# A change to a kernel

A Trainium2 kernel in raw Bass. Each change is traced through the code before it is run; then its result is given, and at the end why.

## The inputs

From the reference program:

~~~python
D_MODEL = 1024
BATCH = 1
SEQ = 512
DEPTH = 1
DEC_BATCH = 1
DEC_SEQ = 32
PAST_LEN = 128
CHUNK = 64
N_HEADS = D_MODEL // 128
HEAD_DIM = 64
V_DIM = 2 * HEAD_DIM
QK_WIDTH = N_HEADS * 2 * HEAD_DIM
V_WIDTH = N_HEADS * V_DIM
ROT_DIM = HEAD_DIM // 4
ROPE_THETA = 500000.0
ATTN_SCALE = HEAD_DIM ** -0.5
Q_BLOCK = 128
POOL_WINDOWS = (2, 4, 8, 16)
N_POOL_GROUPS = 4
POOL_WIDTH = D_MODEL // 2
POOL_GROUP_DIM = POOL_WIDTH // N_POOL_GROUPS
POOL_BUF = max(POOL_WINDOWS) - 1
N_EXPERT_GROUPS = 4
EXPERTS_PER_GROUP = 4
N_EXPERTS = N_EXPERT_GROUPS * EXPERTS_PER_GROUP
EXPERT_TOP_K = 2
EXPERT_HIDDEN = D_MODEL // 2
IN_WIDTH = POOL_WIDTH + 2 * QK_WIDTH + V_WIDTH + 2 * D_MODEL
IN_SPLITS = (POOL_WIDTH, POOL_WIDTH + QK_WIDTH, POOL_WIDTH + 2 * QK_WIDTH, POOL_WIDTH + 2 * QK_WIDTH + V_WIDTH)
RMS_EPS = 1e-6
kernel_name = 'hybrid_pool_diffattn_hiermoe_stream_step'
~~~

The reference program's inputs, by name, type and shape:

~~~text
x_prompt: float32 [1, 512, 1024]
x_sample: float32 [1, 32, 1024]
cache_k: float32 [1, 1, 128, 8, 128]
cache_v: float32 [1, 1, 128, 8, 128]
state_pool: float32 [1, 1, 15, 512]
norm_mix_g: float32 [1, 1024]
w_in: float32 [1, 1024, 5632]
b_gate: float32 [1, 2048]
lambda_q1: float32 [1, 64]
lambda_k1: float32 [1, 64]
lambda_q2: float32 [1, 64]
lambda_k2: float32 [1, 64]
subln_g: float32 [1, 128]
pool_w: float32 [1, 4, 128, 128]
pool_scale: float32 [1, 512]
w_pool_branch: float32 [1, 512, 1024]
w_attn_branch: float32 [1, 1024, 1024]
w_out: float32 [1, 1024, 1024]
norm_ffn_g: float32 [1, 1024]
w_router_group: float32 [1, 1024, 4]
b_router_group: float32 [1, 4]
w_router_expert: float32 [1, 4, 1024, 4]
b_router_expert: float32 [1, 4, 4]
w_expert_gate: float32 [1, 16, 1024, 512]
w_expert_up: float32 [1, 16, 1024, 512]
w_expert_down: float32 [1, 16, 512, 1024]
final_norm_g: float32 [1024]
~~~

## The kernel

This version passes the check below. Parts that the changes do not touch are left out, as marked.

~~~python
import math
from contextlib import ExitStack
import concourse.bass as bass
import numpy as np
from concourse import mybir
F32 = mybir.dt.float32
F32R = mybir.dt.float32r
I32 = mybir.dt.int32
ALU = mybir.AluOpType
ACT = mybir.ActivationFunctionType
AX = mybir.AxisListType
P = 128
D = 1024
KD = D // P
SEQ, DEC, PAST = 512, 32, 128
TOK = SEQ + DEC
HALF = TOK // 2
NT = 5
LAST = P - DEC
HEADS, HD, CHUNK = 8, 64, 64
POOLW, NG, GD, BUF = 512, 4, 128, 15
WINDOWS = (2, 4, 8, 16)
EPS = 1e-6
SCALE = HD ** -0.5
LAM_INIT = 0.8 - 0.6 * math.exp(-0.3 * 0)
ROT, THETA = 16, 500000.0
EXPERTS, EG, EPG, HID = 16, 4, 4, 512
Q0, GATE0 = POOLW, POOLW + 3 * D
NEG = -1e30
CLAMP, BIG_SCALE, BIG_SUM = 1.5e18, 2.0 ** -70, 2.0 ** 116
TILES_PER_EXPERT = -(-TOK // P)
ROWS = TILES_PER_EXPERT * EXPERTS
NO_ROW = 2048
UW = BUF + SEQ + BUF + DEC
US = BUF + SEQ + BUF
SLOT = 1024
RA, S, RM = 4, 4, 24
C_ID, C_COS, C_SIN, C_INV, C_TRI, C_ONE = 0, 128, 288, 448, 508, 636
C_IOTA, C_VAL, C_LIST, C_STEP, C_TILE, C_NONE, C_SLOT, C_W = (
# ... lines 40 to 47 left out
    for col, f in ((C_COS, np.cos), (C_SIN, np.sin)):
# ... lines 49 to 67 left out
def build(nc, a, o):
    base0 = nc.sbuf_base
    base0 = (base0 + 63) // 64 * 64
    K = 1024
    ends = [0]
    def at(name, off, shape, dt=F32):
        n = int(np.prod(shape[1:])) * 4
        ends[0] = max(ends[0], off + n)
        return nc.alloc_sbuf_tensor_at(name, shape, dt, offset=base0 + off)
    def region(off):
        pos = [off]
        def take(name, shape, dt=F32):
            t = at(name, pos[0], shape, dt)
            pos[0] += (int(np.prod(shape[1:])) * 4 + 31) // 32 * 32
            return t
        take.pos = pos
        return take
    with ExitStack() as ctx:
        sem = lambda n: ctx.enter_context(nc.semaphore(n))
        wh = at("wh", 0, [P, S, SLOT], F32R)
        wl = at("wl", 16 * K, [P, S, SLOT], F32R)
# ... lines 89 to 115 left out
        HR = 58 * K + 64
        assert small.pos[0] <= HR, small.pos[0]
        hr = region(HR)
        qkv = hr("qkv", [P, NT, 384])
        E = [hr("E0", [P, 2, 384]), hr("E1", [P, 2, 512])]
        qh = hr("qh", [P, TOK], F32R)
        ql = hr("ql", [P, TOK], F32R)
        kh = hr("kh", [P, SEQ], F32R)
        kl = hr("kl", [P, SEQ], F32R)
        kth = hr("kth", [P, 2 * P], F32R)
        ktl = hr("ktl", [P, 2 * P], F32R)
        vh = hr("vh", [P, NT + 1, P], F32R)
        vl = hr("vl", [P, NT + 1, P], F32R)
        ath = hr("ath", [P, 4, P], F32R)
        atl = hr("atl", [P, 4, P], F32R)
        assert hr.pos[0] <= 99 * K, hr.pos[0]
        r0 = region(HR)
        sq = r0("sq", [P, 2, D])
        xn = r0("xn", [P, 2, D])
        r1 = region(HR)
        dd = r1("dd", [P, NG, TOK])
        ddh = r1("ddh", [P, NG, TOK], F32R)
        ddl = r1("ddl", [P, NG, TOK], F32R)
        B1 = r1("B1", [P, NG, UW])
        r2 = region(HR)
        mh = r2("mh", [P, KD, TOK], F32R)
# ... lines 142 to 161 left out
        hTh = at("hTh", 119 * K, [P, KD, TOK], F32R)
        hTl = at("hTl", 136 * K, [P, KD, TOK], F32R)
        mA = at("mA", 153 * K, [P, KD, TOK])
        U = at("U", 153 * K, [P, NG, UW])
# ... lines 166 to 199 left out
        ps = ctx.enter_context(nc.psum_tensor("ps", [P, 8, 512], F32))
        h2d = nc.dram_tensor("h2_rows", [TOK, D], F32, kind="Internal").ap()
        yd = nc.dram_tensor("expert_rows", [2 * TOK, D], F32, kind="Internal").ap()
# ... lines 203 to 213 left out
        acc_mm, acc_ev, rope_done, vhi_done, vlo_done, ckv_in, kv_out = (sem(n) for n in (
            "acc_mm", "acc_ev", "rope_done", "vhi_done", "vlo_done", "ckv_in", "kv_out"))
        tr_mm, tr_hi, tr_lo, sc_mm, nb_done, exp_done, am_done, ta_mm, ath_done, atl_done, av_mm, av_ev = (
            sem(n) for n in ("tr_mm", "tr_hi", "tr_lo", "sc_mm", "nb_done", "exp_done", "am_done", "ta_mm",
                             "ath_done", "atl_done", "av_mm", "av_ev"))
        an_done, at_mm, at_hi, at_lo = sem("an_done"), sem("at_mm"), sem("at_hi"), sem("at_lo")
        ab_sum, ab_hi, ab_lo, o_mm, o_ev = (sem(n) for n in (
            "ab_sum", "ab_hi", "ab_lo", "o_mm", "o_ev"))
        gb_in, h2_done, h2_mm, h2_ev, lg_mm, gd_done, ge_done, sel_done, pos_mm, hot_done, ls_mm, id_done, xg_clear = (
            sem(n) for n in ("gain_in", "h2_done", "h2_mm", "h2_ev", "lg_mm", "gd_done", "ge_done",
                             "sel_done", "pos_mm", "hot_done", "list_mm", "id_done", "xg_clear"))
        eps_done, warm_chain = sem("eps_done"), sem("warm_chain")
        cum_done, gb_mm, gb_ev, gate_done = sem("cum_done"), sem("gate_mm"), sem("gate_ev"), sem("gate_done")
        sp_go = sem("sp_go")
        m_raw = [sem(f"m_raw{i}") for i in range(RM)]
        m_hi, m_lo, m_mm, p_ch, p_go, xg_mm, xg_hi, xg_lo = (sem(n) for n in (
            "m_hi", "m_lo", "m_mm", "pool_chain", "pool_go", "xg_mm", "xg_hi", "xg_lo"))
        si_done, hid_done, hid_mm, hid_hi, hid_lo, y_ev = (sem(n) for n in (
            "silu_done", "hid_done", "hid_mm", "hid_hi", "hid_lo", "y_ev"))
        g_in = [sem(f"gather_in{i}") for i in range(2)]
        y_out = [sem(f"y_out{i}") for i in range(2)]
# ... lines 235 to 239 left out
        col = lambda t: slice(P * t, P * t + P) if t < 4 else slice(TOK - P, TOK)
        w_in = a["w_in"][0]
        def columns(w, c0, rows0, rows=4):
            return w[rows0 * P:(rows0 + rows) * P, c0:c0 + 256].rearrange("(k p) n -> p k n", p=P)
        ws, jobs = [], []
        def job(stage, i, views):
            jobs.append((stage, i, list(range(len(ws), len(ws) + len(views)))))
            ws.extend(views)
# ... lines 248 to 261 left out
        NCH = O0 + 8
        LAST_ROWS, MAP = (next(j for j, (s, i, _) in enumerate(jobs) if (s, i) == v) for v in (("last", 0), ("pl", 1)))
# ... lines 264 to 266 left out
        WH = 768
        FINAL = (0, 4, 1, 2, 3)
        HALVES = (slice(0, HD), slice(HD, P))
        GATE_BLOCKS = {0: (2,), 2: (3,), 3: (4,), 4: (5,)}
        def words(n):
            if n < H0:
                return 512 if n == jobs[MAP][2][0] else SLOT
            return WH if n < GB0 else SLOT
        def later_source(n):
            if n < AB0:
                m, q = divmod(n - GB0, 2)
                return columns(w_in, GATE0 + D + 256 * m, 4 * q)
            if n < O0:
                m, q = divmod(n - AB0, 2)
                return columns(a["w_attn_branch"][0], 256 * m, 4 * q)
            m, q = divmod(n - O0, 4)
            return a["w_out"][0][2 * P * q:2 * P * (q + 1), 512 * m:512 * (m + 1)].rearrange("(k p) n -> p k n", p=P)
        def head_source(h, k):
            return w_in[P * k:P * (k + 1), Q0:Q0 + 3 * D].rearrange(
                "p (s h c) -> p s h c", s=3, h=HEADS)[:, :, h, :]
        def arrival(n):
            return raw_in[n % RA], 16 * sum(1 for m in range(n + 1) if m % RA == n % RA and not H0 <= m < GB0)
        def raw_view(n, src):
            d = rawA[:, n % RA, 0:words(n)]
            return d.rearrange("p (k n) -> p k n", k=src.shape[1])
# ... lines 292 to 294 left out
        def split_slot(n):
            if n < O0 + S:
                return wh[:, n % S, :], wl[:, n % S, :]
            i, j = divmod(n - O0 - S, 2)
            return woh[i][:, j, :], wol[i][:, j, :]
# ... lines 300 to 306 left out
            def load(n, src):
                if n >= RA:
                    sp.wait_ge(lo_done, n - RA + 1)
                sp.dma_start(raw_view(n, src), src).then_inc(raw_in[n % RA], 16)
# ... lines 311 to 334 left out
            def load_head(n, h, q):
                sp.wait_ge(lo_done, n - RA + 1)
                sp.sem_inc(sp_go, 1)
                for k in range(2):
                    d = rawA[:, (H0 + q) % RA, 384 * k:384 * k + 384].rearrange("p (s c) -> p s c", s=3)
                    sp.dma_start(d, head_source(h, 2 * q + k)).then_inc(raw_h[(H0 + q) % RA], 16)
# ... lines 341 to 361 left out
            def head_out(g):
                sp.wait_ge(rope_done, g + 1)
                sp.sem_inc(sp_go, 1)
                for j, (dp, ds) in enumerate(((new_k, new_ks), (new_v, new_vs))):
                    c = slice(P * (j + 1), P * (j + 2))
                    sp.dma_start(dp[:, g, :].rearrange("(t p) c -> p t c", p=P), qkv[:, 0:4, c]).then_inc(kv_out, 16)
                    sp.dma_start(ds[:, g, :], qkv[LAST:P, 4, c]).then_inc(kv_out, 16)
# ... lines 369 to 380 left out
            def moe_load(slot, e, c):
                d = rawM[:, slot, :]
                if c < 8:
                    half, q = divmod(c, 4)
                    d = d.rearrange("p (k m n) -> p k m n", k=2, m=2)
                    for m in range(2):
                        src = moe_src[m][e, 2 * P * q:2 * P * (q + 1), 256 * half:256 * (half + 1)]
                        sp.dma_start(d[:, :, m, :], src.rearrange("(k p) n -> p k n", p=P)).then_inc(m_raw[slot], 16)
                else:
                    sp.dma_start(d, moe_src[2][e, P * (c - 8):P * (c - 7), :]).then_inc(m_raw[slot], 16)
# ... lines 391 to 407 left out
            def next_load(slot, e, c, n):
                sp.wait_ge(m_lo, n - RM + 1)
                sp.sem_inc(sp_go, 1)
                moe_load(slot, e, c)
# ... lines 412 to 441 left out
            def y_out_rows(t):
                dst, r = (o["y_prompt"][0, t * P:(t + 1) * P], slice(0, P)) if t < 4 else (o["y_sample"][0], slice(LAST, P))
                sp.dma_start(dst, ob[r, t, :]).then_inc(f_out, 16)
# ... lines 445 to 458 left out
        def _(pool):
            def gather(i, par, copies):
                pool.tensor_copy(idn[:, par:par + 1], idi[:, bass.ds(i, 1)]).then_inc(p_ch, 1)
                pool.wait_ge(p_ch, copies)
                pool.sem_inc(p_go, 1)
                pool.indirect_dma_start(xg[:, par, :], None, h2d[:, :],
                                        bass.IndirectOffsetOnAxis(ap=idn[:, par:par + 1], axis=0),
                                        bounds_check=TOK - 1, oob_is_err=False).then_inc(g_in[par], 16)
            def scatter(i, par):
                pool.wait_ge(y_ev, 2 * i + 3)
                pool.sem_inc(p_go, 1)
                pool.tensor_copy(ydn[:, par:par + 1], ydi[:, bass.ds(i, 1)]).then_inc(p_ch, 1)
                pool.wait_ge(p_ch, 2 * i + 4)
                pool.sem_inc(p_go, 1)
                pool.indirect_dma_start(yd[:, :], bass.IndirectOffsetOnAxis(ap=ydn[:, par:par + 1], axis=0),
                                        yb[:, par, :], None, bounds_check=2 * TOK - 1, oob_is_err=False).then_inc(y_out[par], 16)
            for t in range(NT):
                pool.wait_ge(h2_done, t + 1)
                if t < 4:
                    pool.dma_start(h2d[t * P:(t + 1) * P], hb[:, t % 2, :]).then_inc(y_out[t % 2], 16)
                else:
                    pool.dma_start(h2d[SEQ:TOK], hb[LAST:P, t % 2, :]).then_inc(y_out[t % 2], 16)
            pool.wait_ge(o_mm, NT)
            pool.memset(xg[:], 0.0).then_inc(xg_clear, 1)
# ... lines 483 to 488 left out
            def pair(ip):
                for par in range(2):
                    i = 2 * ip + par
                    pool.wait_ge(xg_mm, i + 1)
                    pool.sem_inc(p_go, 1)
                    gather(i + 2, par, 2 * i + 3)
                    scatter(i, par)
# ... lines 496 to 506 left out
        def _(act):
            def hi(n, w=None):
                if H0 <= n < GB0:
                    act.wait_ge(raw_h[n % RA], 32 * ((n - H0) // 4 + 1))
# ... lines 511 to 518 left out
                w = words(n)
                nc.scalar.activation(split_slot(n)[0][:, 0:w], rawA[:, n % RA, 0:w], ACT.Copy).then_inc(hi_done, 1)
            split = [0]
            def split_to(n):
                while split[0] <= n:
                    hi(split[0])
                    split[0] += 1
            def root(rows, t, scratch, done):
                roots[0] += 1
                nc.scalar.activation(scratch, x[rows, t, :], ACT.Square, accum_out=rsx[rows, t:t + 1]).then_inc(ach, 1)
                act.wait_ge(ach, roots[0])
                nc.scalar.activation(rsx[rows, t:t + 1], rsx[rows, t:t + 1], ACT.Sqrt, scale=1.0 / D,
                                     bias=eps[rows]).then_inc(done, 1)
            roots, every, warms = [0], slice(0, P), [0]
            def warm(function):
                warms[0] += 1
                if warms[0] > 1:
                    act.wait_ge(warm_chain, warms[0] - 1)
                nc.scalar.activation(warmed[:], eps[:], function).then_inc(warm_chain, 1)
            act.wait_ge(eps_done, 1)
            warm(ACT.Sqrt)
            for t in range(NT):
                act.wait_ge(x_in[t], 16 if t < 4 else 32)
                root(every, t, sq[:, t % 2, :], rt_done)
            for t in range(NT):
                act.wait_ge(xt_mm, t + 1)
                b, n0, c0 = 2 * (t % 4), P if t < 4 else DEC, P * t
                v = ps[:, b:b + 2, :].rearrange("p b (k n) -> p b k n", k=4)[:, :, :, P - n0:P]
                nc.scalar.activation(hTh[:, :, c0:c0 + n0].rearrange("p (b k) n -> p b k n", b=2), v,
                                     ACT.Copy).then_inc(xt_hi, 1)
                split_to(t - 1)
            act.wait_ge(st_mm, 1)
            act.wait_ge(pad_done, 1)
            nc.scalar.activation(U[:, :, BUF + SEQ:US], ps[:, 2, :].rearrange("p (g n) -> p g n", g=4)[:, :, 0:BUF],
                                 ACT.Copy).then_inc(st_ev, 1)
            act.wait_ge(lam_s, 1)
            nc.scalar.activation(lame[:], lame[:], ACT.Exp).then_inc(lam_e, 1)
            act.wait_ge(w_small, 14 * 16)
            for j, (stage, i, chunks) in enumerate(jobs):
# ... lines 558 to 567 left out
                if stage == "u":
                    n1 = SEQ - HALF
                    nc.scalar.activation(U[:, 2 * i:2 * i + 2, BUF:BUF + HALF], acc[:, :, 0, :], ACT.Copy)
                    nc.scalar.activation(U[:, 2 * i:2 * i + 2, BUF + HALF:BUF + SEQ], acc[:, :, 1, 0:n1], ACT.Copy)
                    nc.scalar.activation(U[:, 2 * i:2 * i + 2, US:UW], acc[:, :, 1, n1:HALF], ACT.Copy).then_inc(ws_act, 1)
                elif stage == "gA":
                    for c in range(2):
# ... lines 575 to 577 left out
                    if i == 1:
                        act.wait_ge(pool_done, 1)
                        nc.scalar.activation(ddh[:], dd[:], ACT.Copy).then_inc(dh_done, 1)
                elif stage == "last":
                    nc.scalar.activation(pst[96:P, :, :], ps[96:P, b:b + 2, :], ACT.Copy).then_inc(ws_act, 1)
                elif stage == "pl":
                    for c in range(2):
# ... lines 585 to 588 left out
            def hi_head(q, n, rnd, w=WH):
                sl = (H0 + q) % S
                if w == WH:
                    act.wait_ge(raw_h[sl], 32 * (rnd + 1))
                else:
                    act.wait_ge(*arrival(n))
                act.wait_ge(mm_done, n - S + 1)
                nc.scalar.activation(wh[:, sl, 0:w], rawA[:, sl, 0:w], ACT.Copy).then_inc(hi_done, 1)
            def evacuate(h):
                for t in range(NT):
                    if t < 4:
                        act.wait_ge(acc_mm, 4 * h + t + 1)
                    else:
                        act.wait_ge(mm_done, H0 + 4 * h + 4)
                    if t == 0 and not (isinstance(h, int) and h == 0):
                        act.wait_ge(kv_out, 64 * h)
                        act.wait_ge(tr_lo, 2 * h)
                        act.wait_ge(vlo_done, h)
                    nc.scalar.activation(qkv[:, t, :], ps[:, t, 0:384], ACT.Copy).then_inc(acc_ev, 1)
            def step(g, s):
                if s >= 2:
                    act.wait_ge(av_mm, NT * g + s - 1)
                    nc.scalar.activation(bsq[:], ps[:, 7, 0:P], ACT.Square, scale=BIG_SCALE,
                                         accum_out=ssb[:, s - 2, bass.ds(g, 1)])
                    nc.scalar.activation(att[:, s - 2, g, :], ps[:, 7, 0:P], ACT.Copy).then_inc(av_ev, 1)
                if 1 <= s <= NT:
                    kb = s if s < NT else 2
                    act.wait_ge(ta_mm, NT * g + s)
                    nc.scalar.activation(ath[:, 0:kb, :], ps[:, 7, 0:kb * P].rearrange("p (k n) -> p k n", k=kb),
                                         ACT.Copy).then_inc(ath_done, 1)
                if s < NT:
                    n = P * (s + 1) if s < 4 else 2 * P
                    act.wait_ge(nb_done, NT * g + s + 1)
                    if s >= 2:
                        act.wait_ge(ta_mm, NT * g + s - 1)
                    elif not (isinstance(g, int) and g == 0):
                        act.wait_ge(ta_mm, NT * g)
                    for m in range(2):
                        ins = nc.scalar.activation(E[s % 2][:, m, 0:n], ps[:, 5 + m, 0:n], ACT.Exp,
                                                   bias=nb[:, s % 2, m:m + 1], scale=SCALE,
                                                   accum_out=esum[:, s % 2, m:m + 1])
                    ins.then_inc(exp_done, 1)
            def attend(g, nxt, gate_blocks={}):
                act.wait_ge(acc_ev, NT * (g + 1))
                if not (isinstance(g, int) and g == 0):
                    act.wait_ge(av_mm, NT * g)
                act.wait_ge(ckv_in, 32 * (g + 1))
                nc.scalar.activation(vh[:, 0:NT, :], qkv[:, :, 2 * P:3 * P], ACT.Copy)
                nc.scalar.activation(vh[:, NT, :], ckv[:, 1, :], ACT.Copy).then_inc(vhi_done, 1)
                act.wait_ge(tr_mm, 2 * g + 1)
                nc.scalar.activation(qh[:, 0:SEQ], ps[:, 5, :], ACT.Copy)
                nc.scalar.activation(kh[:], ps[:, 6, :], ACT.Copy).then_inc(tr_hi, 1)
                act.wait_ge(tr_mm, 2 * g + 2)
                nc.scalar.activation(qh[:, SEQ:TOK], ps[:, 7, LAST:P], ACT.Copy)
                nc.scalar.activation(kth[:], ps[:, 7, P:3 * P], ACT.Copy).then_inc(tr_hi, 1)
                nxt(3)
                nxt(4)
                for s in range(NT):
                    for b in gate_blocks.get(s, ()):
                        gate_block(b)
                    step(g, s)
                    if s == 2:
                        nxt(5)
                    if s == 4:
                        nxt(6)
            def gate_block(b):
                if b % 2:
                    act.wait_ge(mm_done, GB0 + b + 1)
                else:
                    act.wait_ge(gb_mm, b // 2 + 1)
                nc.scalar.activation(gate[:, b, :].rearrange("p (h n) -> p h n", h=2),
                                     ps[:, 2 * (b % 2):2 * (b % 2) + 2, 0:HALF], ACT.Copy).then_inc(gb_ev, 1)
            split_to(H0 + 6)
            act.wait_ge(out_done, 32)
            evacuate(0)
            def head(h, w_next=WH):
                n = H0 + 4 * h
                if not (isinstance(h, int) and h == 1):
                    step(h - 2, NT)
                    step(h - 2, NT + 1)
                attend(h - 1, lambda k: hi_head(k % 4, n + k, h + k // 4, WH if k == 3 else w_next))
                evacuate(h)
# ... lines 671 to 687 left out
            for t in range(NT):
# ... lines 689 to 691 left out
                nc.scalar.activation(hTh[:, :, c0:c0 + n0].rearrange("p (b k) n -> p b k n", b=2), v,
                                     ACT.Copy, scale=sbg[:, 0:1]).then_inc(at_hi, 1)
            split_to(AB0 + 3)
            for c in range(KD):
                if c == 0:
                    act.wait_ge(gb_ev, KD)
                nc.scalar.activation(gate[:, c, :], gate[:, c, :], ACT.Sigmoid, bias=bg[:, KD + c:KD + c + 1]).then_inc(gate_done, 1)
            for m in range(4):
                split_to(AB0 + 2 * m + 4)
                act.wait_ge(ab_sum, m + 1)
                nc.scalar.activation(mh[:, 2 * m:2 * m + 2, :], mA[:, 2 * m:2 * m + 2, :], ACT.Copy).then_inc(ab_hi, 1)
            split_to(NCH - 1)
            for t in range(NT):
# ... lines 705 to 711 left out
                nc.scalar.activation(h2T[:].rearrange("p (b k) n -> p b k n", b=2),
                                     ps[:, 4:6, :].rearrange("p b (k n) -> p b k n", k=4), ACT.Copy).then_inc(h2_ev, 1)
            act.wait_ge(gd_done, 1)
            nc.scalar.activation(rt[:, 8:13, :], rt[:, 8:13, :], ACT.Exp).then_inc(ge_done, 1)
            warm(ACT.Silu)
            def m_hi_split(n, par, c, rnd, first=False):
                slot = 12 * par + c
                act.wait_ge(m_raw[slot], (32 if c < 8 else 16) * (rnd + 1))
                if first:
                    act.wait_ge(o_mm, NT)
                else:
                    act.wait_ge(m_mm, n - S + 2)
                nc.scalar.activation(wh[:, c % S, :], rawM[:, slot, :], ACT.Copy).then_inc(m_hi, 1)
            def rows_hi(i, par):
                act.wait_ge(xg_mm, i + 1)
                nc.scalar.activation(xh[:].rearrange("p (b k) n -> p b k n", b=2),
                                     ps[:, 2:4, :].rearrange("p b (k n) -> p b k n", k=4), ACT.Copy).then_inc(xg_hi, 1)
            def item(ip, par):
                i = 2 * ip + par
                n0 = 24 * ip + 12 * par
                def ahead(c):
                    if c < 12:
                        m_hi_split(n0 + c, par, c, ip)
                    else:
                        m_hi_split(n0 + c, 1 - par, c - 12, ip + par)
                for c in range(3, 7):
                    ahead(c)
                for half in range(2):
# ... lines 740 to 745 left out
                    nc.scalar.activation(hh[:, 2 * half:2 * half + 2, :],
                                         ps[:, 4, 256 * half:256 * half + 256].rearrange("p (k n) -> p k n", k=2),
                                         ACT.Copy).then_inc(hid_hi, 1)
                    for c in ((9,) if half == 0 else (11, 12)):
                        ahead(c)
# ... lines 751 to 755 left out
                for b in range(2):
                    nc.scalar.activation(yb[:, par, 512 * b:512 * b + 512], ps[:, 5 + b, :], ACT.Copy).then_inc(y_ev, 1)
            for c in range(3):
                m_hi_split(c, 0, c, 0, first=True)
# ... lines 760 to 771 left out
            def scaled(t):
                act.wait_ge(f_inv, t + 1)
                nc.scalar.activation(ob[:, t, :], x[:, t, :], ACT.Copy, scale=rsx[:, t:t + 1]).then_inc(f_scaled, 1)
            for j, t in enumerate(FINAL):
                act.wait_ge(f_sum, j + 1)
# ... lines 777 to 782 left out
        def _(dve):
            V = nc.vector
            links = [0]
            def link(ins, base=0):
                links[0] += 1
                ins.then_inc(dch, 1)
                dve.wait_ge(dch, base + links[0])
            def lo(n):
                dve.wait_ge(hi_done, n + 1)
                w = words(n)
                h, l = split_slot(n)
                V.tensor_tensor(l[:, 0:w], rawA[:, n % RA, 0:w], h[:, 0:w].bitcast(F32),
                                ALU.subtract).then_inc(lo_done, 1)
            split = [0]
            def split_to(n):
                while split[0] <= n:
                    lo(split[0])
                    split[0] += 1
            V.memset(eps[:], EPS).then_inc(eps_done, 1)
            V.memset(U[:, :, 0:BUF], 0.0).then_inc(pad_done, 1)
            V.memset(idi[:, ROWS:ROWS + 2], 0)
            dve.wait_ge(gb_in, 16)
            def rows_lo(t):
                b, n0, c0 = 2 * (t % 4), P if t < 4 else DEC, P * t
                v = ps[:, b:b + 2, :].rearrange("p b (k n) -> p b k n", k=4)[:, :, :, P - n0:P]
                oh = hTh[:, :, c0:c0 + n0].bitcast(F32).rearrange("p (b k) n -> p b k n", b=2)
                ol = hTl[:, :, c0:c0 + n0].rearrange("p (b k) n -> p b k n", b=2)
                return v, oh, ol
            for t in range(NT + 1):
                if t < NT:
                    dve.wait_ge(rt_done, t + 1)
                    link(V.reciprocal(rsx[:, t:t + 1], rsx[:, t:t + 1]))
                    if t >= 2:
                        dve.wait_ge(xt_mm, t - 1)
                    V.scalar_tensor_tensor(out=xn[:, t % 2, :], in0=x[:, t, :], scalar=rsx[:, t:t + 1], in1=gb[:],
                                           op0=ALU.mult, op1=ALU.mult).then_inc(xn_done, 1)
                if t:
                    dve.wait_ge(xt_hi, t)
                    v, oh, ol = rows_lo(t - 1)
                    V.tensor_tensor(ol, v, oh, ALU.subtract).then_inc(xt_lo, 1)
                    split_to(t - 2)
            dve.wait_ge(w_small, 14 * 16)
            for i in range(2):
                ins = V.scalar_tensor_tensor(out=lamv[:, 2 * i, :], in0=lamv[:, 2 * i, :], scalar=1.0,
                                             in1=lamv[:, 2 * i + 1, :], op0=ALU.mult, op1=ALU.mult,
                                             accum_out=lame[:, i:i + 1])
            ins.then_inc(lam_s, 1)
            V.tensor_scalar(sbg[:], sbg[:], 1.0 - LAM_INIT, None, ALU.mult)
            dve.wait_ge(lam_e, 1)
            V.scalar_tensor_tensor(out=nlam[:], in0=lame[:, 1:2], scalar=-LAM_INIT, in1=lame[:, 0:1],
                                   op0=ALU.add, op1=ALU.subtract).then_inc(lam_done, 1)
            def pool_steps():
                dve.wait_ge(ws_act, 2)
# ... lines 836 to 857 left out
            for j, (stage, i, chunks) in enumerate(jobs):
# ... lines 859 to 865 left out
                if stage == "last":
                    dve.wait_ge(dh_done, 1)
                    V.tensor_tensor(ddl[:], dd[:], ddh[:].bitcast(F32), ALU.subtract).then_inc(dl_done, 1)
                if stage == "pl":
                    dve.wait_ge(ws_act, count(act_jobs, j))
# ... lines 871 to 881 left out
                                    gate[:, 2 * i:2 * i + 2, :].rearrange("p c (h n) -> p c h n", h=2),
                                    ALU.mult).then_inc(ws_dve, 1)
            def lo_head(q, n, w=WH):
                sl = (H0 + q) % S
                dve.wait_ge(hi_done, n + 1)
                V.tensor_tensor(wl[:, sl, 0:w], rawA[:, sl, 0:w], wh[:, sl, 0:w].bitcast(F32),
                                ALU.subtract).then_inc(lo_done, 1)
            per_head = 1 + 6 * NT
            per_tail = 6
            def step(g, s, lk):
                if 1 <= s <= NT:
                    t = s - 1
                    n = P * (t + 1) if t < 4 else 2 * P
                    dve.wait_ge(exp_done, NT * g + s)
                    lk(V.reciprocal(rinv[:, t % 2, :], esum[:, t % 2, :]))
                    V.tensor_tensor(rinv[:, t % 2, 1:2], rinv[:, t % 2, 1:2], nlam[:], ALU.mult)
                    a0, a1 = E[t % 2][:, 0, 0:n], E[t % 2][:, 1, 0:n]
                    lk(V.tensor_scalar(a0, a0, rinv[:, t % 2, 0:1], None, ALU.mult))
                    V.scalar_tensor_tensor(out=a0, in0=a1, scalar=rinv[:, t % 2, 1:2], in1=a0,
                                           op0=ALU.mult, op1=ALU.add).then_inc(am_done, 1)
                if s < NT:
                    n = P * (s + 1) if s < 4 else 2 * P
                    dve.wait_ge(sc_mm, NT * g + s + 1)
                    unseen = ps[0:HD, 5:7, n - CHUNK:n] if s < 4 else ps[:, 5:7, 0:LAST]
                    lk(V.memset(unseen, NEG))
                    lk(V.tensor_reduce(mx[:, s % 2, :], ps[:, 5:7, 0:n], AX.X, ALU.max))
                    V.tensor_scalar(nb[:, s % 2, :], mx[:, s % 2, :], -SCALE, None, ALU.mult).then_inc(nb_done, 1)
                if 1 <= s <= NT:
                    kb = s if s < NT else 2
                    dve.wait_ge(ath_done, NT * g + s)
                    V.tensor_tensor(atl[:, 0:kb, :], ps[:, 7, 0:kb * P].rearrange("p (k n) -> p k n", k=kb),
                                    ath[:, 0:kb, :].bitcast(F32), ALU.subtract).then_inc(atl_done, 1)
                if s >= 2:
                    dve.wait_ge(av_ev, NT * g + s - 1)
                    lk(V.tensor_scalar(asq[:], att[:, s - 2, g, :], CLAMP, -CLAMP, ALU.min, ALU.max))
                    ins = V.scalar_tensor_tensor(out=asq[:], in0=asq[:], scalar=1.0,
                                                 in1=asq[:], op0=ALU.mult, op1=ALU.mult,
                                                 accum_out=ssa[:, s - 2, bass.ds(g, 1)])
                    lk(ins)
            def rope(g, lk):
                v = qkv[:, :, 0:256].rearrange("p t (g d) -> p t g d", g=4)
                x1, x2 = v[:, :, :, 0:8], v[:, :, :, 8:16]
                cos = cst[:, C_COS:C_COS + 160].rearrange("p (t g d) -> p t g d", t=NT, g=4)
                sin = cst[:, C_SIN:C_SIN + 160].rearrange("p (t g d) -> p t g d", t=NT, g=4)
                tmp = [rot[:, r, :].rearrange("p (t g d) -> p t g d", t=NT, g=4) for r in range(4)]
                dve.wait_ge(acc_ev, NT * (g + 1))
                V.tensor_tensor(tmp[0], x1, cos, ALU.mult)
                V.tensor_tensor(tmp[1], x2, sin, ALU.mult)
                V.tensor_tensor(tmp[2], x2, cos, ALU.mult)
                lk(V.tensor_tensor(tmp[3], x1, sin, ALU.mult))
                V.tensor_tensor(x1, tmp[0], tmp[1], ALU.subtract)
                V.tensor_tensor(x2, tmp[2], tmp[3], ALU.add).then_inc(rope_done, 1)
            def attend(g, nxt, lk):
                dve.wait_ge(vhi_done, g + 1)
                V.tensor_tensor(vl[:, 0:NT, :], qkv[:, :, 2 * P:3 * P], vh[:, 0:NT, :].bitcast(F32), ALU.subtract)
                V.tensor_tensor(vl[:, NT, :], ckv[:, 1, :], vh[:, NT, :].bitcast(F32), ALU.subtract).then_inc(vlo_done, 1)
                dve.wait_ge(tr_hi, 2 * g + 1)
                V.tensor_tensor(ql[:, 0:SEQ], ps[:, 5, :], qh[:, 0:SEQ].bitcast(F32), ALU.subtract)
                V.tensor_tensor(kl[:], ps[:, 6, :], kh[:].bitcast(F32), ALU.subtract).then_inc(tr_lo, 1)
                dve.wait_ge(tr_hi, 2 * g + 2)
                V.tensor_tensor(ql[:, SEQ:TOK], ps[:, 7, LAST:P], qh[:, SEQ:TOK].bitcast(F32), ALU.subtract)
                V.tensor_tensor(ktl[:], ps[:, 7, P:3 * P], kth[:].bitcast(F32), ALU.subtract).then_inc(tr_lo, 1)
                nxt(3)
                nxt(4)
                for s in range(NT):
                    step(g, s, lk)
                    if s == 2:
                        nxt(5)
                    if s == 4:
                        nxt(6)
            dve.wait_ge(lam_done, 1)
            dve.wait_ge(out_done, 32)
            split_to(H0 + 6)
            d1 = links[0] + per_head - per_tail
            def head(h, w_next=WH):
                n = H0 + 4 * h
                first = isinstance(h, int) and h == 1
                base = 0 if first else d1 + per_head * (h - 2)
                if not first:
                    links[0] = 0
                lk = lambda ins: link(ins, base)
                if not first:
                    step(h - 2, NT, lk)
                rope(h - 1, lk)
                if not first:
                    step(h - 2, NT + 1, lk)
                attend(h - 1, lambda k: lo_head(k % 4, n + k, WH if k == 3 else w_next), lk)
                assert links[0] == (d1 if first else per_head)
            head(1)
            with dve.Fori(2, HEADS - 1) as h:
                head(h)
            head(HEADS - 1, SLOT)
            links[0] = d1 + per_head * (HEADS - 2)
            split[0] = GB0 + 3
            step(HEADS - 2, NT, link)
            rope(HEADS - 1, link)
            step(HEADS - 2, NT + 1, link)
            attend(HEADS - 1, lambda k: split_to({3: GB0 + 3, 4: GB0 + 5, 5: GB0 + 7, 6: AB0 + 1}[k]), link)
            step(HEADS - 1, NT, link)
            step(HEADS - 1, NT + 1, link)
            big, one = BIG_SUM / (BIG_SCALE ** -2), 2.0 ** 128 * BIG_SCALE ** 2
            link(V.tensor_scalar(fin[:], ssb[:], big, None, ALU.is_ge))
            link(V.tensor_scalar(isb[:], ssb[:], one, 2.0 ** -40 * BIG_SCALE ** -2 / P, ALU.min, ALU.mult))
            link(V.tensor_tensor(isb[:], isb[:], fin[:], ALU.mult))
# ... lines 986 to 993 left out
            for t in range(NT + 1):
# ... lines 995 to 997 left out
                if t:
                    dve.wait_ge(at_hi, t)
                    v, oh, ol = rows_lo(t - 1)
                    V.scalar_tensor_tensor(out=ol, in0=v, scalar=sbg[:, 0:1], in1=oh, op0=ALU.mult,
                                           op1=ALU.subtract).then_inc(at_lo, 1)
            for m in range(4):
                b = 4 * (m % 2)
# ... lines 1005 to 1009 left out
                link(V.tensor_tensor(four(gt[:]), acc, four(gate[:, 2 * m:2 * m + 2, :]), ALU.mult))
                V.tensor_tensor(mA[:, 2 * m:2 * m + 2, :], mA[:, 2 * m:2 * m + 2, :], gt[:], ALU.add).then_inc(ab_sum, 1)
                dve.wait_ge(ab_hi, m + 1)
                V.tensor_tensor(ml[:, 2 * m:2 * m + 2, :], mA[:, 2 * m:2 * m + 2, :],
                                mh[:, 2 * m:2 * m + 2, :].bitcast(F32), ALU.subtract).then_inc(ab_lo, 1)
            split_to(NCH - 1)
            dve.wait_ge(gb_in, 32)
# ... lines 1017 to 1035 left out
            def first_max(src, n, m, onehot, scratch):
                link(V.tensor_reduce(m, src, AX.X, ALU.max))
                link(V.tensor_tensor(scratch, src, bc(m, n), ALU.is_equal))
                link(V.tensor_tensor(scratch, scratch, iota[:, :, 0:n], ALU.mult))
                link(V.tensor_reduce(rt[:, 15, :], scratch, AX.X, ALU.min))
                link(V.tensor_tensor(onehot, iota[:, :, 0:n], bc(rt[:, 15, :], n), ALU.is_equal))
# ... lines 1042 to 1095 left out
                def ahead(c):
                    slot = (12 * par + c) % RM
                    dve.wait_ge(m_hi, n0 + c + 1)
                    V.tensor_tensor(wl[:, c % S, :], rawM[:, slot, :], wh[:, c % S, :].bitcast(F32),
                                    ALU.subtract).then_inc(m_lo, 1)
# ... lines 1101 to 1117 left out
            def rows(i):
                dve.wait_ge(xg_hi, i + 1)
                V.tensor_tensor(xl[:].rearrange("p (b k) n -> p b k n", b=2),
                                ps[:, 2:4, :].rearrange("p b (k n) -> p b k n", k=4),
                                xh[:].bitcast(F32).rearrange("p (b k) n -> p b k n", b=2), ALU.subtract).then_inc(xg_lo, 1)
# ... lines 1123 to 1157 left out
        def _(pe):
            T = nc.tensor
            def three(out, sh, sl, mh_, ml_, start, stop, **kw):
                T.matmul(out, sh, mh_, start=start, stop=False, **kw)
                T.matmul(out, sh, ml_, start=False, stop=False, **kw)
                return T.matmul(out, sl, mh_, start=False, stop=stop, **kw)
# ... lines 1164 to 1224 left out
            def project(h, j):
# ... lines 1226 to 1229 left out
                wc = slice(384 * k, 384 * k + 384)
                for t in range(NT):
                    if j == 0:
                        if isinstance(h, int) and h == 0:
                            if t == 0:
                                pe.wait_ge(ws_act, len(act_jobs))
                                pe.wait_ge(ws_dve, len(dve_jobs))
                        else:
                            pe.wait_ge(acc_ev, NT * (h - 1) + t + 1)
                    ins = three(ps[:, t, 0:384], hTh[:, j, col(t)], hTl[:, j, col(t)], wh[:, sl, wc], wl[:, sl, wc],
                                j == 0, j == KD - 1)
                    if j == KD - 1 and t < 4:
                        ins.then_inc(acc_mm, 1)
                if k == 1:
                    ins.then_inc(mm_done, 1)
            def turn(g):
                pe.wait_ge(rope_done, g + 1)
                if not (isinstance(g, int) and g == 0):
                    pe.wait_ge(exp_done, NT * g)
                for m in range(2):
# ... lines 1250 to 1258 left out
            def scores(g, t):
                if t == 0:
                    pe.wait_ge(tr_lo, 2 * (g + 1))
                else:
                    pe.wait_ge(exp_done, NT * g + t)
                n = P * (t + 1) if t < 4 else 2 * P
                for low_q, low_k in ((False, False), (True, False), (False, True)):
                    for m, r in enumerate(HALVES):
                        keys = (kl if low_k else kh)[r, 0:n] if t < 4 else (ktl if low_k else kth)[r, :]
                        ins = T.matmul(ps[:, 5 + m, 0:n], (ql if low_q else qh)[r, col(t)], keys,
                                       start=not (low_q or low_k), stop=low_k)
                ins.then_inc(sc_mm, 1)
            def turn_probs(g, t):
                pe.wait_ge(am_done, NT * g + t + 1)
                if t:
                    pe.wait_ge(av_ev, NT * g + t)
                for kb in range(t + 1 if t < 4 else 2):
                    ins = T.transpose(ps[:, 7, P * kb:P * kb + P], E[t % 2][:, 0, P * kb:P * kb + P], id_m)
                ins.then_inc(ta_mm, 1)
            def values(g, t):
                pe.wait_ge(atl_done, NT * g + t + 1)
                vs = range(t + 1) if t < 4 else (4, NT)
                for kb, v in enumerate(vs):
                    ins = three(ps[:, 7, 0:P], ath[:, kb, :], atl[:, kb, :], vh[:, v, :], vl[:, v, :],
                                kb == 0, kb == len(vs) - 1)
                ins.then_inc(av_mm, 1)
            def attend_step(g, s):
                if s >= 2:
                    values(g, s - 2)
                if s < NT:
                    scores(g, s)
                if 1 <= s <= NT:
                    turn_probs(g, s - 1)
            for j in range(KD):
                project(0, j)
            def head(h):
                for j in range(2):
                    project(h, j)
                    if not (isinstance(h, int) and h == 1):
                        attend_step(h - 2, NT + j)
                turn(h - 1)
                project(h, 2)
                for s in range(NT):
                    attend_step(h - 1, s)
                    project(h, s + 3)
# ... lines 1304 to 1307 left out
            def gate_block(b):
                if b < 2:
                    pe.wait_ge(acc_ev, NT * (HEADS - 1) + 2 * b + 2)
                else:
                    pe.wait_ge(gb_ev, b - 1)
# ... lines 1313 to 1332 left out
                attend_step(HEADS - 1, s)
            gate_block(6)
            attend_step(HEADS - 1, NT)
            attend_step(HEADS - 1, NT + 1)
            gate_block(7)
            for t in range(NT):
                pe.wait_ge(an_done, t + 1)
                if t == 0:
                    pe.wait_ge(acc_ev, NT * HEADS)
                if t < 2:
                    pe.wait_ge(gb_ev, KD - 1 + t)
                if t == 2:
                    pe.wait_ge(exp_done, NT * HEADS)
                if t == 3:
                    pe.wait_ge(av_ev, NT * HEADS)
                if t == 4:
                    pe.wait_ge(at_lo, 1)
                for k in range(KD):
                    ins = T.transpose(ps[:, 2 * (t % 4) + k // 4, P * (k % 4):P * (k % 4 + 1)], att[:, t, k, :], id_m)
# ... lines 1352 to 1357 left out
            def turn_rows(t):
                pe.wait_ge(h2_done, t + 1)
                if t:
                    pe.wait_ge(h2_ev, t)
                for k in range(KD):
                    ins = T.transpose(ps[:, 4 + k // 4, P * (k % 4):P * (k % 4 + 1)], hb[:, t % 2, P * k:P * k + P], id_m)
                ins.then_inc(h2_mm, 1)
            def logits(t):
                pe.wait_ge(h2_ev, t + 1)
                for k in range(KD):
                    ins = T.matmul(ps[:, 6, 20 * t:20 * t + 20], h2T[:, k, :], wr[:, k, :], start=(k == 0), stop=(k == KD - 1))
                ins.then_inc(lg_mm, 1)
# ... lines 1370 to 1405 left out
            def gathered(ip, par, i):
                pe.wait_ge(g_in[par], 16 * (ip + 1))
                pe.wait_ge(xg_lo, i)
                for k in range(KD):
                    ins = T.transpose(ps[:, 2 + k // 4, P * (k % 4):P * (k % 4 + 1)], xg[:, par, P * k:P * k + P], id_m)
                ins.then_inc(xg_mm, 1)
# ... lines 1412 to 1414 left out
                def up(c):
                    pe.wait_ge(m_lo, n0 + c + 1)
                    for kk in range(2):
                        k = 2 * (c % 4) + kk
                        wc = slice(512 * kk, 512 * kk + 512)
                        ins = three(ps[:, c // 4, :], xh[:, k, :], xl[:, k, :], wh[:, c % S, wc], wl[:, c % S, wc],
                                    k == 0, k == KD - 1)
                    ins.then_inc(m_mm, 1)
                def turn_hidden(half):
                    pe.wait_ge(hid_done, 2 * i + half + 2)
                    for k in range(2 * half, 2 * half + 2):
                        ins = T.transpose(ps[:, 4, P * k:P * k + P], hid[:, P * k:P * k + P], id_m)
                    ins.then_inc(hid_mm, 1)
                def down(k):
                    c = 8 + k
                    pe.wait_ge(m_lo, n0 + c + 1)
                    for b in range(2):
                        wc = slice(512 * b, 512 * b + 512)
                        ins = three(ps[:, 5 + b, :], hh[:, k, :], hl[:, k, :], wh[:, c % S, wc], wl[:, c % S, wc],
                                    k == 0, k == 3)
                    ins.then_inc(m_mm, 1)
# ... lines 1436 to 1462 left out
_INS = ["x_prompt", "x_sample", "cache_k", "cache_v", "state_pool", "norm_mix_g", "w_in", "b_gate", "lambda_q1",
# ... lines 1464 to 1466 left out
_OUTS = [("y_prompt", (1, SEQ, D)), ("y_sample", (1, DEC, D)),
# ... lines 1468 to 1471 left out
def kernel(**inputs):
# ... lines 1473 to 1479 left out
    for name in _INS + ["cst"]:
        v = arrays[f"in_{name}"]
        a[name] = nc.dram_tensor(f"in_{name}", v.shape, F32, kind="ExternalInput").ap()
    for name, shape in _OUTS:
        o[name] = nc.dram_tensor(f"out_{name}", shape, F32, kind="ExternalOutput").ap()
# ... lines 1485 to 1488 left out
~~~

## The check

Each version is built for the chip and then run in the instruction-level simulator with its race detector on. The run must end, and the outputs must be finite and agree with the reference within bounds. A version can fail by a data race, a semaphore race, a deadlock, NaN or inf, wrong values, a read of memory that it has not written, or a refusal by the build. The simulator fills memory that was never written with NaN and refuses most reads of bytes that still belong to an earlier tile.

## Change 1, to the kernel above

~~~diff
--- before.py
+++ after.py
@@ -129,6 +129,9 @@
         ath = hr("ath", [P, 4, P], F32R)
         atl = hr("atl", [P, 4, P], F32R)
         assert hr.pos[0] <= 99 * K, hr.pos[0]
+        dec = at("dec", 94 * K, [P, 2 * DEC * (KD + 1)], F32R)
+        dec_lo = dec[:, 2 * DEC:].rearrange("p (k n) -> p k n", k=KD)[:, :, 0:DEC]
+        dec_hi = dec[:, 2 * DEC:].rearrange("p (k n) -> p k n", k=KD)[:, :, DEC:2 * DEC]
         r0 = region(HR)
         sq = r0("sq", [P, 2, D])
         xn = r0("xn", [P, 2, D])
@@ -222,7 +225,7 @@
         gb_in, h2_done, h2_mm, h2_ev, lg_mm, gd_done, ge_done, sel_done, pos_mm, hot_done, ls_mm, id_done, xg_clear = (
             sem(n) for n in ("gain_in", "h2_done", "h2_mm", "h2_ev", "lg_mm", "gd_done", "ge_done",
                              "sel_done", "pos_mm", "hot_done", "list_mm", "id_done", "xg_clear"))
-        eps_done, warm_chain = sem("eps_done"), sem("warm_chain")
+        eps_done, warm_chain, dec_done = sem("eps_done"), sem("warm_chain"), sem("dec_done")
         cum_done, gb_mm, gb_ev, gate_done = sem("cum_done"), sem("gate_mm"), sem("gate_ev"), sem("gate_done")
         sp_go = sem("sp_go")
         m_raw = [sem(f"m_raw{i}") for i in range(RM)]
@@ -544,6 +547,8 @@
                 act.wait_ge(xt_mm, t + 1)
                 b, n0, c0 = 2 * (t % 4), P if t < 4 else DEC, P * t
                 v = ps[:, b:b + 2, :].rearrange("p b (k n) -> p b k n", k=4)[:, :, :, P - n0:P]
+                if t == 4:
+                    nc.scalar.activation(dec_hi.rearrange("p (b k) n -> p b k n", b=2), v, ACT.Copy)
                 nc.scalar.activation(hTh[:, :, c0:c0 + n0].rearrange("p (b k) n -> p b k n", b=2), v,
                                      ACT.Copy).then_inc(xt_hi, 1)
                 split_to(t - 1)
@@ -633,6 +638,7 @@
                 if not (isinstance(g, int) and g == 0):
                     act.wait_ge(av_mm, NT * g)
                 act.wait_ge(ckv_in, 32 * (g + 1))
+                act.wait_ge(dec_done, g + 1)
                 nc.scalar.activation(vh[:, 0:NT, :], qkv[:, :, 2 * P:3 * P], ACT.Copy)
                 nc.scalar.activation(vh[:, NT, :], ckv[:, 1, :], ACT.Copy).then_inc(vhi_done, 1)
                 act.wait_ge(tr_mm, 2 * g + 1)
@@ -800,6 +806,7 @@
                     split[0] += 1
             V.memset(eps[:], EPS).then_inc(eps_done, 1)
             V.memset(U[:, :, 0:BUF], 0.0).then_inc(pad_done, 1)
+            V.memset(dec[:, 0:2 * DEC].bitcast(F32), 0.0)
             V.memset(idi[:, ROWS:ROWS + 2], 0)
             dve.wait_ge(gb_in, 16)
             def rows_lo(t):
@@ -819,6 +826,8 @@
                 if t:
                     dve.wait_ge(xt_hi, t)
                     v, oh, ol = rows_lo(t - 1)
+                    if t == NT:
+                        V.tensor_tensor(dec_lo.rearrange("p (b k) n -> p b k n", b=2), v, oh, ALU.subtract)
                     V.tensor_tensor(ol, v, oh, ALU.subtract).then_inc(xt_lo, 1)
                     split_to(t - 2)
             dve.wait_ge(w_small, 14 * 16)
@@ -925,6 +934,9 @@
                 sin = cst[:, C_SIN:C_SIN + 160].rearrange("p (t g d) -> p t g d", t=NT, g=4)
                 tmp = [rot[:, r, :].rearrange("p (t g d) -> p t g d", t=NT, g=4) for r in range(4)]
                 dve.wait_ge(acc_ev, NT * (g + 1))
+                ins = V.tensor_tensor(qkv[LAST:P, 4, :], ps[2 * DEC:LAST, 4, 0:384], qkv[LAST:P, 4, :], ALU.add)
+                ins.then_inc(dec_done, 1)
+                dve.wait_ge(dec_done, g + 1)
                 V.tensor_tensor(tmp[0], x1, cos, ALU.mult)
                 V.tensor_tensor(tmp[1], x2, sin, ALU.mult)
                 V.tensor_tensor(tmp[2], x2, cos, ALU.mult)
@@ -1236,8 +1248,15 @@
                                 pe.wait_ge(ws_dve, len(dve_jobs))
                         else:
                             pe.wait_ge(acc_ev, NT * (h - 1) + t + 1)
-                    ins = three(ps[:, t, 0:384], hTh[:, j, col(t)], hTl[:, j, col(t)], wh[:, sl, wc], wl[:, sl, wc],
-                                j == 0, j == KD - 1)
+                            if t == 4:
+                                pe.wait_ge(dec_done, h)
+                    if t < 4:
+                        ins = three(ps[:, t, 0:384], hTh[:, j, col(t)], hTl[:, j, col(t)], wh[:, sl, wc], wl[:, sl, wc],
+                                    j == 0, j == KD - 1)
+                    else:
+                        both = dec[:, 2 * DEC * j:2 * DEC * j + P]
+                        T.matmul(ps[:, t, 0:384], both, wh[:, sl, wc], start=j == 0, stop=False)
+                        ins = T.matmul(ps[:, t, 0:384], both, wl[:, sl, wc], start=False, stop=j == KD - 1)
                     if j == KD - 1 and t < 4:
                         ins.then_inc(acc_mm, 1)
                 if k == 1:
@@ -1339,6 +1358,7 @@
                 pe.wait_ge(an_done, t + 1)
                 if t == 0:
                     pe.wait_ge(acc_ev, NT * HEADS)
+                    pe.wait_ge(dec_done, HEADS)
                 if t < 2:
                     pe.wait_ge(gb_ev, KD - 1 + t)
                 if t == 2:
~~~

### Trace

1. The hunks in order.
   - `dec` is placed at 94K with 576 words per partition in F32R, with views `dec_lo` and `dec_hi`.
   - Semaphore `dec_done` is added.
   - ACT copies the tile-4 transposed columns from banks 0 and 1 into `dec_hi`.
   - ACT `attend` waits for `dec_done >= g + 1`.
   - DVE clears `dec[:, 0:64]`.
   - DVE writes `dec_lo` when t == NT.
   - DVE `rope` adds bank 4 partitions 64 to 95 into `qkv[96:128, 4, :]`, increments `dec_done` and waits for it.
   - PE `project` waits for `dec_done >= h` at j = 0, t = 4, and uses two matmuls per k for tile 4.
   - PE waits for `dec_done >= HEADS` before the final att transposes.

2. Does `dec` share bytes with something live? HR is 58·1024 + 64 = 59456.
   - qkv ends at 67136, E0 at 70208 and E1 at 74304. qh, ql, kh and kl end at 82752.
   - kth and ktl end at 84800, vh and vl at 90944, ath and atl at 95040.
   - `dec` runs from 96256 to 98560, below 99K = 101376.
   - xn ends at 75840. B1 ends at 59456 + 3·8704 + 9184 = 94752.
   
   The printed tensors used before and during the heads miss it. Lines 89 to 115 and 142 to 161 are left out, so other placements are not judged. mh is used only after the heads.

3. Is the packed layout right? Block k occupies columns 64+64k to 64+64k+63, with lo first and hi second. `both` for j is columns 64j to 64j+127.
   - For j = 0 these are the 64 zero columns, lo_0 and hi_0.
   - For j = 3 these are columns 192 to 319: lo_2, hi_2, lo_3, hi_3.
   - For j = 7 these are columns 448 to 575, the end of the tensor.
   
   Output partitions 64 to 95 accumulate lo·w and partitions 96 to 127 accumulate hi·w, each with wh and wl. Partitions 0 to 63 hold finite sums from the preceding block. The add brings lo·w onto hi·w in rows 96 to 127, which are the decode rows `LAST:P`. The arithmetic gives the intended product, plus the small lo·lo term.

4. Who writes `dec` before the first read? ACT writes `dec_hi` just before the hTh copy that carries `xt_hi` 5. DVE waits for `xt_hi` 5, then writes `dec_lo`, then the hTl write carries `xt_lo` 5. The memset lies earlier on the DVE queue. The skill page on PSUM states that the VectorE and ScalarE queues are strict FIFO. PE already reads hTh and hTl in `project`, under names guarded by those counts; that particular PE wait lies in left-out lines.

5. Are the new operands legal? The add has one PSUM input at partition 64 and one SBUF input at 96, with output at 96 over 32 partitions. The Trainium skill's Vector engine page concerns two SBUF inputs in different quadrants; here there is one SBUF input. The moving width of 384 words fits one bank, and `both` is 128 columns. The zero columns are written through an F32 view of an F32R tensor; the Trainium skill does not say whether a build accepts that for a later F32R matmul, so a small doubt remains there.

6. Does bank 4 stay intact until the add? `evacuate(g)` copies `ps[:, 4, 0:384]` and brings `acc_ev` to 5(g+1). DVE waits for that count, then reads bank 4. PE `project(h, 0)` at t = 4 waits for `acc_ev >= 5h` and `dec_done >= h`, which comes from `rope(h-1)`. The overwrite is ordered after the read. The price of this order has to be checked against the queue positions of `rope`.

7. First trip, h = 1. DVE `head(1)` skips `step`, so `rope(0)` runs first: it waits for `acc_ev` 5, adds and sets `dec_done` to 1. PE `project(1, 0)` at t = 4 waits for 1, which is reached. ACT `attend(0)` waits for 1 as well. PE then runs `turn(0)` and `attend_step(0, 0)` to `attend_step(0, 4)`. The values run for t = 0, 1, 2, leaving `av_mm` = 3, while `turn_probs` runs for t = 0 to 3, leaving `ta_mm` = 4. ACT `evacuate(1)` can bring `acc_ev` to 10.

8. Next trip, h = 2. What must happen before `dec_done` reaches 2? Only `rope(1)` raises it, and DVE `head(2)` has:
   - `step(h - 2, NT, lk)`
   - `rope(h - 1, lk)`
   
   `step(0, 5)` first waits for `exp_done` 5, which is reachable, and raises `am_done` to 5. It then executes `dve.wait_ge(ath_done, NT * g + s)`, which is `ath_done >= 5`.

9. Who raises `ath_done` to 5? ACT `step(0, 5)` in its `head(2)` does. It first waits for `av_mm >= 4` and later for `ta_mm >= 5`. `av_mm` 4 comes from PE `values(0, 3)` and `ta_mm` 5 from PE `turn_probs(0, 4)`. Both are inside `attend_step(0, 5)`.

10. Where is `attend_step(0, 5)` on PE? In `head(2)` the loop is `project(h, j)` followed by `attend_step(h - 2, NT + j)`. So `project(2, 0)` comes first. At t = 4 it reaches `pe.wait_ge(acc_ev, 10)`, which is met, then `pe.wait_ge(dec_done, 2)`. The cycle is:
   - PE waits for `dec_done` 2, held by DVE `rope(1)`.
   - DVE sits before `rope(1)` in `step(0, 5)`, waiting for `ath_done` 5.
   - ACT waits for `av_mm` 4, which PE issues only after its own wait.

11. Can anything outside break the cycle? `dec_done` has exactly one increment site in the diff, in `rope`, and one has fired. `av_mm` and `ta_mm` for head 0's last steps come only from `attend_step` after the blocked matmul. Before the change, PE passed `project(2, 0)` with no wait on `dec_done` and did not need `rope(1)` until `turn(1)`, which follows both `attend_step(0, 5)` and `attend_step(0, 6)`. That slack is gone. The left-out part of `project` precedes the t loop and cannot remove the printed wait.

12. A middle trip, h = 4, has the same shape: PE needs `dec_done` 4 before `attend_step(2, 5)`, and DVE needs `ath_done` 15 before `rope(3)`. The last DVE `rope(7)` also follows `step(6, 5)`. On PE the tail and `dec_done >= 8` before the transposes are not reached.

13. Weighing. Layout, space, bank ordering and first writes hold in the printed lines. The F32 view of the zero columns leaves a small chance of a build refusal. The wait cycle at h = 2 holds on every schedule, since it follows from the program order of three engines. The forecast is a deadlock in the second pass of the head pipeline.

Verdict before the run: it deadlocks (chance of passing: 3 in 100).

### Result

The version deadlocked.

~~~text
DeadlockException: Deadlock detected!
simulate(): machine quiescent with 10 timeline(s) still parked — deadlock:
  Core 0: DVE waits for ACT, ACT waits for PE, PE waits for DVE.
  The program has branches, so an instruction said to be still to come may never run.
  Core 0: DVE is stuck at I-2629 (TensorTensor, kernel.py:921): ath_done (Sem155) is 4 and must be >= 5. ACT I-1418 (Activation, kernel.py:622) would add 1, but comes 5 instructions after I-7553, where ACT is stuck; 15 more instructions would add to it.
  Core 0: ACT is stuck at I-7553 (FusedRegOps, just before kernel.py:616): av_mm (Sem157) is 3 and must be >= 4. PE I-5043 (Matmult, kernel.py:1175) would add 1, but comes 14 instructions after I-5023, where PE is stuck; 16 more instructions would add to it.
  Core 0: PE is stuck at I-5023 (Matmult, kernel.py:1258): dec_done (Sem183) is 1 and must be >= 2. DVE I-2658 (TensorTensor, kernel.py:937) would add 1, but comes 9 instructions after I-2629, where DVE is stuck; 2 more instructions would add to it.
  Core 0: PL is stuck at I-969 (DMACopy, kernel.py:481): h2_done (Sem169) is 0 and must be >= 1. DVE I-3280 (TensorScalarPtr, kernel.py:1039) would add 1, but comes 330 instructions after I-2629, where DVE is stuck; 4 more instructions would add to it.
  Core 0
~~~

## Trying a fix

Steps 8 to 10 found this cycle: DVE lacks `ath_done` 5 (has 4), ACT `av_mm` 4 (has 3), PE `dec_done` 2 (has 1). The repair must issue the bank 4 add before `step(h - 2, NT, lk)`; here it is also put before the tail's `step(HEADS - 2, NT, link)`.

~~~diff
--- before.py
+++ after.py
@@ -928,4 +928,8 @@
                                                  accum_out=ssa[:, s - 2, bass.ds(g, 1)])
                     lk(ins)
+            def join(g):
+                dve.wait_ge(acc_ev, NT * (g + 1))
+                ins = V.tensor_tensor(qkv[LAST:P, 4, :], ps[2 * DEC:LAST, 4, 0:384], qkv[LAST:P, 4, :], ALU.add)
+                ins.then_inc(dec_done, 1)
             def rope(g, lk):
                 v = qkv[:, :, 0:256].rearrange("p t (g d) -> p t g d", g=4)
@@ -935,6 +939,4 @@
                 tmp = [rot[:, r, :].rearrange("p (t g d) -> p t g d", t=NT, g=4) for r in range(4)]
                 dve.wait_ge(acc_ev, NT * (g + 1))
-                ins = V.tensor_tensor(qkv[LAST:P, 4, :], ps[2 * DEC:LAST, 4, 0:384], qkv[LAST:P, 4, :], ALU.add)
-                ins.then_inc(dec_done, 1)
                 dve.wait_ge(dec_done, g + 1)
                 V.tensor_tensor(tmp[0], x1, cos, ALU.mult)
@@ -973,4 +975,5 @@
                     links[0] = 0
                 lk = lambda ins: link(ins, base)
+                join(h - 1)
                 if not first:
                     step(h - 2, NT, lk)
@@ -985,4 +988,5 @@
             head(HEADS - 1, SLOT)
             links[0] = d1 + per_head * (HEADS - 2)
+            join(HEADS - 1)
             split[0] = GB0 + 3
             step(HEADS - 2, NT, link)
~~~

`join(h - 1)` needs only `acc_ev` 5h, which `evacuate(h - 1)` supplies before ACT reaches `step(h - 2, NT)`. PE then passes `dec_done` and reaches `attend_step(h - 2, NT)`. The add still occurs once per head and leaves the link counts unchanged. `rope` keeps its wait, so its reads and the next increment stay ordered. The SP order and placements near 94K in left-out lines, and values not yet compared, are the remaining risks; a pass is likely. Chance of passing: 82 in 100.

The patched version passed the check.

The run confirms that with `join` ahead of `step`, all heads finish with correct values; the patched version was not run on a chip. The cause's "must issue the bank 4 add before `step(h - 2, NT, lk)`" is too strict: with PE's wait left where it is, the add need only precede `dve.wait_ge(ath_done, NT * g + s)` inside it. The fault is cured and the packing kept. The lines of that `step` up to `am_done`, which could run before `evacuate(h - 1)` had ended, now wait for its `acc_ev` counts too.

## Why change 1 failed

The deciding rule is from the code: each engine runs its waits in program order. Before the change, the only printed wait in `project(2, 0)` was on `acc_ev`, and the first printed wait of PE that needs `rope(1)` was in `turn(1)`, after both remaining steps of head 0.

A chip would hang too; the Trainium skill's page on debugging hangs lists unsatisfiable semaphore waits as a cause.

The trace in hindsight. The forecast was right, and steps 8 to 10 decided it. Step 4 left PE's wait on the transposed rows to unprinted lines. Step 2 left other placements to unprinted lines. The doubt of step 5, whether the F32 view of the zero columns is accepted, is settled for build and simulator: the failing version was built and ran, and the patched version passed with that memset, the packed layout and the bank 4 add kept. What a chip does with those operands is not run.

To carry over. When a new wait makes one engine depend on an increment placed late in another engine's loop body, list every wait ahead of that increment in the same trip and check that none needs, directly or through a third engine, work the first engine issues only after its new wait. Do this for the first trip that overlaps the previous one, since the very first trip may skip those steps.
